# A change to a kernel

A Trainium2 kernel in raw Bass for eight cores. Each change is traced through the code before it is run; then its result is given, and at the end why.

## The inputs

From the reference program:

~~~python
D_MODEL = 2048
BATCH = 2
SEQ = 4096
DEPTH = 2
DEC_BATCH = 16
DEC_SEQ = 16
PAST_LEN = 2048
CHUNK = 64
N_MIXERS = 2
N_CONV_LAYERS = (DEPTH + 1) // 2
N_ATTN_LAYERS = DEPTH // 2
CONV_WIDTH = 31
CONV_STATE = CONV_WIDTH - 1
HEAD_DIM = 64
N_HEADS = D_MODEL // HEAD_DIM
N_KV_HEADS = N_HEADS // 8
GROUP = N_HEADS // N_KV_HEADS
QKV_DIM = (N_HEADS + 2 * N_KV_HEADS) * HEAD_DIM
WINDOW = 128
WIN_CHUNKS = WINDOW // CHUNK
BAND = WINDOW + CHUNK
N_BUCKETS = 32
MAX_DISTANCE = 128
D_FF = -(-8 * D_MODEL // (3 * 256)) * 256
EPS = 1e-6
kernel_name = "streaming_conformer_swa_sink_hybrid_step"
def setup_inputs(seed: int = 0) -> dict:
    key = jax.random.key(seed)
    ks = jax.random.split(key, 32)
    def nrm(k, shape, scale):
        return jax.random.normal(k, shape, jnp.float32) * scale
    D = D_MODEL
    return {
        "x_prompt": nrm(ks[0], (BATCH, SEQ, D), 1.0),
        "x_sample": nrm(ks[1], (DEC_BATCH, DEC_SEQ, D), 1.0),
        "c_prompt": nrm(ks[2], (BATCH, D), 1.0),
        "c_sample": nrm(ks[3], (DEC_BATCH, D), 1.0),
        "state_conv": nrm(ks[4], (N_CONV_LAYERS, DEC_BATCH, CONV_STATE, D), 0.5),
        "cache_win_k": nrm(ks[5], (N_ATTN_LAYERS, DEC_BATCH, WINDOW, N_KV_HEADS, HEAD_DIM), 1.0),
        "cache_win_v": nrm(ks[6], (N_ATTN_LAYERS, DEC_BATCH, WINDOW, N_KV_HEADS, HEAD_DIM), 1.0),
        "w_mod": nrm(ks[7], (DEPTH, D, 6 * D), 0.5 * D ** -0.5),
        "b_mod": nrm(ks[8], (DEPTH, 6 * D), 0.02),
        "norm_mix": 1.0 + nrm(ks[9], (DEPTH, D), 0.02),
        "norm_ffn": 1.0 + nrm(ks[10], (DEPTH, D), 0.02),
        "w_pw1": nrm(ks[11], (N_CONV_LAYERS, D, 2 * D), D ** -0.5),
        "b_pw1": nrm(ks[12], (N_CONV_LAYERS, 2 * D), 0.02),
        "w_dw": nrm(ks[13], (N_CONV_LAYERS, CONV_WIDTH, D), CONV_WIDTH ** -0.5),
        "b_dw": nrm(ks[14], (N_CONV_LAYERS, D), 0.02),
        "conv_ln_g": 1.0 + nrm(ks[15], (N_CONV_LAYERS, D), 0.02),
        "conv_ln_b": nrm(ks[16], (N_CONV_LAYERS, D), 0.02),
        "w_pw2": nrm(ks[17], (N_CONV_LAYERS, D, D), D ** -0.5),
        "b_pw2": nrm(ks[18], (N_CONV_LAYERS, D), 0.02),
        "w_qkv": nrm(ks[19], (N_ATTN_LAYERS, D, QKV_DIM), D ** -0.5),
        "b_qkv": nrm(ks[20], (N_ATTN_LAYERS, QKV_DIM), 0.02),
        "w_o": nrm(ks[21], (N_ATTN_LAYERS, N_HEADS * HEAD_DIM, D), (N_HEADS * HEAD_DIM) ** -0.5),
        "b_o": nrm(ks[22], (N_ATTN_LAYERS, D), 0.02),
        "attn_sinks": nrm(ks[23], (N_ATTN_LAYERS, N_HEADS), 1.0),
        "rel_bias_table": nrm(ks[24], (N_HEADS, N_BUCKETS), 0.5),
        "w_gu": nrm(ks[25], (DEPTH, D, 2 * D_FF), D ** -0.5),
        "w_down": nrm(ks[26], (DEPTH, D_FF, D), D_FF ** -0.5),
        "norm_out": 1.0 + nrm(ks[27], (D,), 0.02),
    }
~~~

## The kernel

This version passes the check below. Parts that the changes do not touch are left out, as marked.

~~~python
import numpy as np
# ... lines 2 to 8 stand in the diff
AF = mybir.ActivationFunctionType
ALU = mybir.AluOpType
D = 2048
KC = 16
DFF = 5632
NFF = 44
SEQ = 4096
NCORES = 8
# ... lines 17 to 23 stand in the diff
VO = {}
_o = 0
for _n, _c in [("bmod", 192), ("nmix", 32), ("nffn", 32), ("bpa", 16), ("bpg", 16), ("bdw", 16), ("lng", 16),
               ("lnb", 16), ("bpw2", 16), ("bq", 16), ("bkd", 4), ("bo", 16), ("nout", 16)]:
    VO[_n] = _o
    _o += _c
NVEC = _o
def t5_bucket_np(rel):
    nb = 16
    max_exact = 8
    ret = np.where(rel > 0, nb, 0)
    n = np.abs(rel)
    nf = np.maximum(n, 1).astype(np.float32)
# ... lines 37 to 45 stand in the diff
        self.sem = es.enter_context(nc.semaphore(name))
        self.n = 0
        self.last = None
        self.marked = True
        self.seen = {}
    def emit(self, inst):
        self.last = inst
        self.marked = False
        return inst
    def tick(self):
        if not self.marked:
            self.n += 1
            self.last.then_inc(self.sem, 1)
            self.marked = True
        return (self.sem, self.n)
    def wait(self, *ts):
        for t in ts:
            if t is None:
                continue
            sem, v = t
            if v <= 0:
                continue
            k = id(sem)
            if self.seen.get(k, 0) >= v:
                continue
# ... lines 71 to 77 stand in the diff
    cT = dt_in("cT", (128, KC, 3))
    flag_d = dt_in("flag", (128, 1))
    stT = dt_in("stT", (2, D, 30))
    ckT = dt_in("ckT", (2, 4, 128, 128))
# ... lines 82 to 93 stand in the diff
    wqkv = dt_in("wqkv", (10, 128, KC, 256))
    wo = dt_in("wo", (8, 128, KC, 256))
    wgu = dt_in("wgu", (88, 128, KC, 256))
    wdn = dt_in("wdn", (96, 128, GRP, 256))
    yT = dt_out("yT", (D, NQ))
    ucT = dt_out("ucT", (D, 62))
    cs_head = dt_out("cs_head", (2, D, 14))
    kp_o = dt_out("kp_o", (128, 256))
    vp_o = dt_out("vp_o", (128, 256))
# ... lines 103 to 121 stand in the diff
        CTs = sb("CTs", (128, KC, 3), F32)
        SCT = sb("SCT", (128, KC, 3), BF16)
        UFs = sb("UFs", (128, 2, 62), F32)
        ESK = sb("ESK", (1, 2, 32), BF16)
# ... lines 126 to 129 left out
        EPSC = sb("EPSC", (128, 1), F32)
        PS = [es.enter_context(nc.psum_tensor(f"ps{i}", [128, 512], F32)) for i in range(8)]
        def carve(raw, off, shape, dtype):
            n = int(np.prod(shape[1:]))
            bs = 2 if dtype == BF16 else 4
            v = raw[:, off:off + n * bs].bitcast(dtype)
            if len(shape) == 3:
                v = v.rearrange("p (a b) -> p a b", b=shape[2])
            elif len(shape) == 4:
# ... lines 139 to 145 stand in the diff
        BKVB = carve(UBraw, 33792 + 2048, (128, 512), F32)
        XP = carve(SCR, 0, (128, KC, 32), F32)
        RSTD = carve(SCR, 2048, (128, NH), F32)
        T1 = carve(SCR, 6912, (128, NH), F32)
        T1B = carve(SCR, 16640, (128, NH), F32)
        SQ = carve(SCR, 11776, (128, 2, NH), BF16)
        SG = carve(SCR, 16640, (128, 2, 512), F32)
        TMPE = carve(SCR, 20736, (128, 512), F32)
# ... lines 154 to 167 stand in the diff
        RDEN = carve(HBraw, 28672, (128, 2, 256), F32)
        OHS = carve(HBraw, 30720, (128, 255), F32)
        TBT = carve(HBraw, 31744, (128, 32), F32)
        PE = Eng(nc, nc.tensor, "s_pe", es)
        ACT = Eng(nc, nc.scalar, "s_act", es)
        DVE = Eng(nc, nc.vector, "s_dve", es)
        SP = Eng(nc, nc.sync, "s_sp", es)
        POOL = Eng(nc, nc.gpsimd, "s_pool", es)
        ld_sem = es.enter_context(nc.semaphore("ld"))
        ld2_sem = es.enter_context(nc.semaphore("ld2"))
        st_sem = es.enter_context(nc.semaphore("st"))
# ... lines 179 to 185 stand in the diff
            cnt[id(sem)] = cnt.get(id(sem), 0) + 1
            return (sem, 16 * cnt[id(sem)])
        def mm(out, lhsT, rhs, start, stop, **kw):
            return PE.emit(nc.tensor.matmul(out, lhsT=lhsT, rhs=rhs, start=start, stop=stop, **kw))
        def act(out, in_, func, **kw):
            return ACT.emit(nc.scalar.activation(out=out, in_=in_, func=func, **kw))
        def barrier():
            ts = [PE.tick(), ACT.tick(), DVE.tick()]
# ... lines 194 to 208 stand in the diff
        for b in range(16):
            wblock(f"mod0_{b}", wmod, b, KC)
# ... lines 211 to 220 stand in the diff
                wblock("kv_v", wqkv, 9, KC)
                for b in range(8):
                    wblock(f"q_{b}", wqkv, b, KC)
                for b in range(8):
                    wblock(f"wo_{b}", wo, b, KC)
            ngrp = (NFF + GRP - 1) // GRP
            for G in range(ngrp):
                j0, j1 = G * GRP, min(NFF, (G + 1) * GRP)
                for j in range(j0, j1):
                    wblock(f"gu{li}_{j}", wgu, 44 * li + j, KC)
                    if li == 0:
                        wblock(f"mod1_{j}", wmod, 48 + j, KC)
                        if j == NFF - 1:
                            for b in range(NFF, 48):
# ... lines 235 to 259 stand in the diff
        dma(SP, XP, xv[:, :, 0:32], ld_sem)
# ... lines 261 to 267 stand in the diff
            dma(SP, cs_head[b], stT[b, :, 16:30], st_sem)
        for b in range(2):
            dma(SP, ks_o[b, 0:112, :], ck[b, 16:128, :], st_sem)
            dma(SP, vs_o[b, 0:112, :], cv[b, 16:128, :], st_sem)
        DVE.wait(t_ld)
        ACT.wait(t_ld)
# ... lines 274 to 310 stand in the diff
            for (a, b_, bi) in [(0, 1152, 0), (1152, 1168, 1), (1168, 1184, 2)]:
                a2, b2 = max(lo, a + off if False else a), min(hi, b_)
                if a2 < b2:
                    out.append((a2, b2, bi))
            return out
        def rms_modulate(li, which, with_pre, part="all", banks=None):
# ... lines 317 to 319 left out
            tiles = [(c0, 512), (512, 1024), (1024, NH)]
            banks = banks or [PS[5], PS[6], PS[7]]
            for c in (range(KC) if part != "apply" else []):
# ... lines 323 to 328 left out
                PE.wait(ta)
# ... lines 330 to 332 left out
            if part != "apply":
                tp = PE.tick()
                ACT.wait(tp)
# ... lines 336 to 338 left out
                DVE.wait(ta)
# ... lines 340 to 347 left out
            DVE.wait(td)
            ACT.wait(td)
            tprev = [None, None]
            for c in range(KC):
# ... lines 352 to 357 left out
                ACT.wait(td)
                for (a, b_, bi) in SEGH:
                    a2 = max(a, c0)
                    act(HB[:, c, a2:b_], Tc[:, a2:b_], AF.Identity, scale=AM[:, c, bi:bi + 1],
                        bias=MOD[:, li, sh0 + c, bi:bi + 1])
                tprev[c % 2] = ACT.tick()
        rms_modulate.sq_free = [None, None]
        def resid_epilogue(bank, ncols, n, xlo, gsrc, bvec):
            ACT.wait(resid_epilogue.tfree)
            for (a, b_, bi) in segs(xlo, xlo + ncols):
                if bvec is None:
                    act(TMPE[:, a - xlo:b_ - xlo], bank[:, a - xlo:b_ - xlo], AF.Identity, scale=gsrc[:, n, bi:bi + 1])
                else:
                    act(TMPE[:, a - xlo:b_ - xlo], bank[:, a - xlo:b_ - xlo], AF.Identity,
                        scale=gsrc[:, n, bi:bi + 1], bias=bvec[:, n, bi:bi + 1])
            ta = ACT.tick()
            DVE.wait(ta)
            DVE.emit(nc.vector.tensor_tensor(out=X[:, n, xlo:xlo + ncols], in0=X[:, n, xlo:xlo + ncols],
                                             in1=TMPE[:, 0:ncols], op=ALU.add))
# ... lines 377 to 388 stand in the diff
                slot, bi = ring_use(f"{wname}_{b}")
                for h in range(2):
                    n = 2 * b + h
                    for (xlo, ncols) in tiles:
                        bank = PS[kk % 2]
                        PE.wait(bfree[kk % 2])
                        for k in range(KC):
                            mm(bank[:, 0:ncols], slot[:, k, 128 * h:128 * h + 128], rhs_of(k, xlo, ncols), k == 0, k == KC - 1)
                        tp = PE.tick()
                        ACT.wait(tp)
                        resid_epilogue(bank, ncols, n, xlo, MOD[:, li, gch:gch + 16, :], G1B)
                        bfree[kk % 2] = ACT.tick()
                        kk += 1
                ring_release(bi)
        def ffn(li, xlo_all, tiles):
# ... lines 404 to 411 left out
            for G in range(ngrp):
# ... lines 413 to 442 left out
                for b in range(8):
                    slot, bi = ring_use(f"dn{li}_{G}_{b}")
                    for h in range(2):
                        n = 2 * b + h
                        for (xlo, ncols) in tiles:
                            bank = PS[6 + dk % 2]
# ... lines 449 to 452 left out
                            tp = PE.tick()
                            ACT.wait(tp)
                            resid_epilogue(bank, ncols, n, xlo, MOD[:, li, gch:gch + 16, :], None)
                            dfree[dk % 2] = ACT.tick()
                            dk += 1
                    ring_release(bi)
        rms_modulate(0, 0, True, part="stats", banks=[PS[1], PS[2], PS[3]])
# ... lines 460 to 479 stand in the diff
                ba, bgt = PS[kk % 2], PS[2 + kk % 2]
                PE.wait(afree[kk % 2], gfree[kk % 2])
                for k in range(KC):
                    mm(ba[:, 0:ncols], slot[:, k, 0:128], HB[:, k, a:b_], k == 0, k == KC - 1)
                tpa = PE.tick()
                for k in range(KC):
# ... lines 486 to 641 stand in the diff
            dma(POOL, KT[:, :, 1152 + 144 * b:1152 + 144 * b + 128], ckT[b].rearrange("g p k -> p g k"), ld2_sem)
            t_c = dma(POOL, VTM[:, 18 + 2 * b, :], cv[b], ld2_sem)
        SP.wait(*tb)
        t_b = dma(SP, BKVB[:, :], bkv_d.partition_broadcast(128), ld_sem)
        tilesK = [(0, 512), (512, 512), (1024, 160)]
        slot, bi = ring_use("kv_k")
        kfree = [None, None]
        kk = 0
        def ktcol(xlo):
            return xlo if xlo < 1152 else (1280 if xlo < 1168 else 1424)
        for g in range(4):
            for (xlo, ncols) in tilesK:
                bank = PS[kk % 2]
# ... lines 655 to 660 left out
                ACT.wait(tp)
# ... lines 662 to 673 left out
        def tm_out(slot_, which, items):
            nonlocal so
            for (hcol, rows, dst) in items:
# ... lines 677 to 681 left out
                DVE.wait(tp, kv_t[so % 2])
# ... lines 683 to 686 left out
                SP.wait(td)
                kv_t[so % 2] = dma(SP, dst, KVST[0:rows, so % 2, :], kvst_sem[so % 2])
# ... lines 689 to 693 left out
        slot, bi = ring_use("kv_v")
        vfree = [None, None]
        vchunks = [(32 + 64 * i, 128 if i < 17 else 64, i) for i in range(18)] + [(32 + 1152, 16, 19), (32 + 1168, 16, 21)]
        for vi, (hcol, rows, vs) in enumerate(vchunks):
# ... lines 698 to 701 left out
            tp = PE.tick()
            DVE.wait(tp)
            DVE.emit(nc.vector.tensor_tensor(out=VTM[0:rows, vs, :], in0=bank[0:rows, 0:256], in1=BKVB[0:rows, 256:512],
                                             op=ALU.add))
            if vs < 2:
                mr = 128 if vs == 0 else 64
                tq = DVE.tick()
                DVE.wait(tq)
                DVE.emit(nc.vector.tensor_scalar_mul(out=VTM[0:mr, vs, :], in0=VTM[0:mr, vs, :], scalar1=FLAG[0:mr, 0:1]))
            vfree[vi % 2] = DVE.tick()
        tm_out(slot, 1, [(32 + 1024, 64, vp_o[0:64, :]), (32 + 1088, 64, vp_o[64:128, :]),
# ... lines 713 to 719 stand in the diff
        for b in range(8):
            slot, bi = ring_use(f"q_{b}")
            for h in range(2):
                n = 2 * b + h
                for (xlo, ncols) in tilesQ:
                    bank = PS[kk % 2]
# ... lines 726 to 729 left out
                    tp = PE.tick()
                    ACT.wait(tp)
                    act(QT[:, n, xlo - 128:xlo - 128 + ncols], bank[:, 0:ncols], AF.Identity,
                        bias=VTs[:, VO["bq"] + n:VO["bq"] + n + 1])
                    qfree[kk % 2] = ACT.tick()
# ... lines 735 to 741 stand in the diff
        t3 = dma(SP, ES64[:, :], sinks_d.partition_broadcast(128), ld_sem)
        ACT.wait(t3)
        act(ES64[:, :], ES64[:, :], AF.Exp)
        ta = ACT.tick()
        DVE.wait(ta)
# ... lines 747 to 754 left out
        barrier()
        for kt, (j0, nj) in enumerate([(0, 128), (128, 64)]):
# ... lines 757 to 760 left out
            DVE.wait(tp)
# ... lines 762 to 768 left out
            PE.wait(td)
        barrier()
# ... lines 771 to 776 left out
        for g in range(4):
            DVE.wait(PE.tick())
            for par in range(2):
                for b3 in range(3):
                    DVE.emit(nc.vector.tensor_copy(
                        out=PT[64:65, 3 * par + b3, 256:512].rearrange("o (a q) -> o a q", q=64),
# ... lines 783 to 789 stand in the diff
                qcol, nq, keys, par = its[i]
                b3 = (gi + i) % 3
                pp = slice(64 * par, 64 * par + 64)
                bS = PS[b3]
                PE.wait(sfree[b3])
                for kt, (kcol, vs, nk, msk) in enumerate(keys):
                    mm(bS[0:nk, 256 * kt:256 * kt + 4 * nq], KT[pp, g, kcol:kcol + nk], QT[pp, 4 * g:4 * g + 4, qcol:qcol + nq],
                       True, True, tile_position=(64 * par, 0))
# ... lines 798 to 812 left out
            def S_exp(i):
# ... lines 814 to 816 left out
                ACT.wait(st[("b", i)], ptfree.get(pb))
# ... lines 818 to 844 left out
            def PV_ln(i):
# ... lines 846 to 850 left out
                if nq == 64:
                    ACT.wait(tp, ofree[b2])
                    act(RDEN[pp, b2, 0:4 * nq], bO[pp, 256:256 + 4 * nq], AF.Ln)
                else:
                    DVE.wait(tp, ofree[b2])
# ... lines 856 to 863 left out
                ACT.wait(ta)
# ... lines 865 to 882 left out
            for i in range(n_it):
# ... lines 884 to 887 left out
                    S_bias(i + 2)
                PV_ln(i)
                PV_mult(i)
                if nxt:
# ... lines 892 to 907 stand in the diff
        for c in range(KC):
            ACT.wait(sqf[c % 2])
            act(SQ[:, c % 2, 32:NH], X[:, c, :], AF.Square)
            ta = ACT.tick()
            PE.wait(ta)
# ... lines 913 to 915 left out
        tp = PE.tick()
        ACT.wait(tp)
        for ti, (a, n_) in enumerate(tilesF):
            act(RSTD[:, 32 + a:32 + a + n_], banks[ti][:, 0:n_], AF.Sqrt, bias=EPSC[:, 0:1], scale=1.0 / D)
        ta = ACT.tick()
        DVE.wait(ta)
        DVE.emit(nc.vector.reciprocal(out=RSTD[:, 160:NH], in_=RSTD[:, 160:NH]))
        td = DVE.tick()
        barrier()
        YS = carve(SCR, 11776, (128, 2, NQ), F32)
        y_t = [None, None]
        for c in range(KC):
# ... lines 928 to 932 left out
            SP.wait(td)
            y_t[c % 2] = dma(SP, yT[128 * c:128 * c + 128, :], YS[:, c % 2, :], yst_sem[c % 2])
        SP.wait(y_t[0], y_t[1], uf_t[0], uf_t[1], kv_t[0], kv_t[1], (st_sem, 16 * cnt[id(st_sem)]))
    return nc
_NC_CACHE = {}
def _host_inputs(inp):
# ... lines 939 to 946 left out
    b_qkv = f(inp["b_qkv"])[0]
    b_pw1 = f(inp["b_pw1"])[0]
    bkd = np.stack([np.concatenate([b_qkv[2048 + 64 * g:2048 + 64 * g + 64]] * 2) for g in range(4)])
    rows = [f(inp["b_mod"]).reshape(192, 128), f(inp["norm_mix"]).reshape(32, 128), f(inp["norm_ffn"]).reshape(32, 128),
            b_pw1[:D].reshape(16, 128), b_pw1[D:].reshape(16, 128), f(inp["b_dw"]).reshape(16, 128),
            f(inp["conv_ln_g"]).reshape(16, 128), f(inp["conv_ln_b"]).reshape(16, 128), f(inp["b_pw2"]).reshape(16, 128),
            b_qkv[:2048].reshape(16, 128), bkd, f(inp["b_o"]).reshape(16, 128), f(inp["norm_out"]).reshape(16, 128)]
# ... lines 954 to 960 stand in the diff
    ohrel[bk, np.arange(255)] = 1.0
    def tile_w(W, nl):
        N = W.shape[1]
        return np.ascontiguousarray(W.reshape(nl, KC, 128, N // 256, 256).transpose(0, 3, 2, 1, 4).reshape(nl * (N // 256), 128, KC, 256))
    w_dn = f(inp["w_down"])
    wdn_t = np.zeros((2, 6, 8, 128, GRP, 256), np.float32)
    for li in range(2):
        for G in range(6):
            j0, j1 = G * GRP, min(NFF, (G + 1) * GRP)
            blk = w_dn[li, j0 * 128:j1 * 128, :].reshape(j1 - j0, 128, 8, 256)
# ... lines 971 to 979 stand in the diff
    }
    maps = []
    for i in range(NCORES):
# ... lines 983 to 985 left out
        lo = t0 - 160
# ... lines 987 to 997 left out
        kk = ckc[2 * i:2 * i + 2]
# ... lines 999 to 1039 left out
~~~

## The check

Each version is built for the chip and then run in the instruction-level simulator with its race detector on. The run must end, and the outputs must be finite and agree with the reference within bounds. A version can fail by a data race, a semaphore race, a deadlock, NaN or inf, wrong values, a read of memory that it has not written, or a refusal by the build. The simulator fills memory that was never written with NaN and refuses most reads of bytes that still belong to an earlier tile.

## Change 1, to the kernel above

~~~diff
--- before.py
+++ after.py
@@ -2,7 +2,7 @@
 import concourse.bass as bass
 import concourse.mybir as mybir
 from concourse.bass_utils import run_bass_kernel_spmd
-from contextlib import ExitStack, suppress
+from contextlib import ExitStack
 F32 = mybir.dt.float32
 BF16 = mybir.dt.bfloat16
 U8 = mybir.dt.uint8
@@ -17,7 +17,8 @@
 EPS = 1e-6
 NX = 1184
 NH = 1216
-NU = 1276
+NU = 1280
+NS = 4
 NQ = 1056
 NKT = 1440
 GRP = 8
@@ -37,9 +38,6 @@
     large = max_exact + (np.log(nf / max_exact) / np.float32(np.log(128 / max_exact)) * (nb - max_exact)).astype(np.int32)
     large = np.minimum(large, nb - 1)
     return ret + np.where(n < max_exact, n, large)
-STOP = None
-class _StopBuild(Exception):
-    pass
 class Eng:
     def __init__(self, nc, eng, name, es):
         self.e = eng
@@ -71,7 +69,7 @@
             self.e.wait_ge(sem, v)
             self.seen[k] = v
 def build_nc():
-    nc = bass.Bass("TRN2", target_bir_lowering=False)
+    nc = bass.Bass("TRN2", target_bir_lowering=False, dynamic_dma_scratch_size=8192)
     dt_in = lambda n, s: nc.dram_tensor(n, list(s), F32, kind="ExternalInput").ap()
     dt_out = lambda n, s: nc.dram_tensor(n, list(s), F32, kind="ExternalOutput").ap()
     xT = dt_in("xT", (D, NH))
@@ -82,12 +80,12 @@
     ck = dt_in("ck", (2, 128, 256))
     cv = dt_in("cv", (2, 128, 256))
     vecsT = dt_in("vecsT", (128, NVEC))
-    wdwT = dt_in("wdwT", (128, 31 * 16))
+    wdwP = dt_in("wdwP", (128, 512))
     bkv_d = dt_in("bkv", (1, 512))
     ohrel = dt_in("ohrel", (32, 255))
     tableT = dt_in("tableT", (32, 32))
     sinks_d = dt_in("sinks", (1, 32))
-    identf = dt_in("identf", (128, 128))
+    m4_d = dt_in("m4", (128, 32))
     wmod = dt_in("wmod", (96, 128, KC, 256))
     wpw1 = dt_in("wpw1", (16, 128, KC, 256))
     wpw2 = dt_in("wpw2", (8, 128, KC, 256))
@@ -103,19 +101,20 @@
     ks_o = dt_out("ks_o", (2, 128, 256))
     vs_o = dt_out("vs_o", (2, 128, 256))
     es = ExitStack()
-    with es, suppress(_StopBuild):
+    with es:
         sb = lambda n, s, d: es.enter_context(nc.sbuf_tensor(n, list(s), d))
         X = sb("X", (128, KC, NX), F32)
         HBraw = sb("HBraw", (128, KC * NH * 2), U8)
-        UBraw = sb("UBraw", (128, KC * NU * 2), U8)
-        RING = sb("RING", (128, 3, KC, 256), BF16)
+        UBraw = sb("UBraw", (128, KC * NX * 2), U8)
+        RING = sb("RING", (128, NS, KC, 256), BF16)
         SCR = sb("SCR", (128, 23808), U8)
         VTs = sb("VTs", (128, NVEC), F32)
         MOD = sb("MOD", (128, 2, 96, 3), F32)
         AM = sb("AM", (128, KC, 3), F32)
         G1B = sb("G1B", (128, KC, 3), F32)
-        IDB = sb("IDB", (128, 128), BF16)
-        IDF = sb("IDF", (128, 128), F32)
+        M4F = sb("M4F", (128, 32), F32)
+        M4 = sb("M4", (128, 32), BF16)
+        ONESF = sb("ONESF", (128, 128), F32)
         ONESB = sb("ONESB", (128, 128), BF16)
         FLAG = sb("FLAG", (128, 1), F32)
         FLAGB = sb("FLAGB", (128, 64), BF16)
@@ -139,7 +138,10 @@
                 v = v.rearrange("p (a b c) -> p a b c", b=shape[2], c=shape[3])
             return v
         HB = carve(HBraw, 0, (128, KC, NH), BF16)
-        UB = carve(UBraw, 0, (128, KC, NU), BF16)
+        U = carve(UBraw, 0, (128, 2, NU), BF16)
+        U4 = carve(UBraw, 5120, (128, 2, 4, NU), BF16)
+        STB = carve(UBraw, 25600, (128, KC, 60), BF16)
+        ZS = carve(UBraw, 0, (128, KC, NX), BF16)
         QT = carve(UBraw, 0, (128, KC, NQ), BF16)
         ACTR = carve(UBraw, 0, (128, 16, NX), BF16)
         KVST = carve(UBraw, 33792, (128, 2, 256), F32)
@@ -154,14 +156,14 @@
         KT = carve(SCR, 0, (128, 4, NKT), BF16)
         VTM = carve(SCR, 11520, (128, 22, 256), BF16)
         YST = carve(SCR, 0, (128, 2, NQ), F32)
-        Z = carve(HBraw, 0, (128, KC, 416), F32)
-        ZB = carve(HBraw, 26624, (128, 2, 416), BF16)
-        ZSQ = carve(HBraw, 28288, (128, 2, 416), BF16)
-        MEAN = carve(SCR, 0, (128, 416), F32)
-        MSQ = carve(SCR, 1664, (128, 416), F32)
-        RSC = carve(SCR, 3328, (128, 416), F32)
-        WDW = carve(SCR, 4992, (128, 31, 16), F32)
-        DG = carve(SCR, 7168, (128, 2, 31, 128), BF16)
+        Z = X
+        ACCZ = carve(SCR, 0, (128, NX), F32)
+        ACC2 = carve(SCR, 4736, (128, NX), F32)
+        SQT = carve(SCR, 9472, (128, 2, 416), F32)
+        TMP2 = carve(SCR, 9472, (128, 2, 512), F32)
+        DG = carve(SCR, 13568, (128, 2, 32, 32), BF16)
+        SGC = carve(SCR, 17664, (128, 2, 512), F32)
+        WP = carve(SCR, 21760, (128, 512), F32)
         BIAS = carve(HBraw, 0, (128, 4, 2, 512), F32)
         PT = carve(HBraw, 16384, (128, 6, 512), BF16)
         SS = carve(HBraw, 22528, (128, 3, 512), F32)
@@ -179,7 +181,8 @@
         kvst_sem = [es.enter_context(nc.semaphore(f"kvst{i}")) for i in range(2)]
         uf_sem = [es.enter_context(nc.semaphore(f"uf{i}")) for i in range(2)]
         yst_sem = [es.enter_context(nc.semaphore(f"yst{i}")) for i in range(2)]
-        slot_sem = [es.enter_context(nc.semaphore(f"slot{i}")) for i in range(3)]
+        slot_sem = [es.enter_context(nc.semaphore(f"slot{i}")) for i in range(NS)]
+        xr_sem = [[es.enter_context(nc.semaphore(f"xr{t}_{q}")) for q in range(4)] for t in range(3)]
         cnt = {}
         def dma(engw, out, in_, sem):
             engw.e.dma_start(out=out, in_=in_).then_inc(sem, 16)
@@ -194,15 +197,6 @@
             for e in (PE, ACT, DVE):
                 e.wait(*ts)
             return ts
-        def checkpoint(stage):
-            if STOP == stage:
-                barrier()
-                SP.wait(PE.tick(), ACT.tick(), DVE.tick())
-                POOL.wait(PE.tick())
-                for sem in [st_sem, ld_sem, ld2_sem] + uf_sem + kvst_sem + yst_sem + slot_sem:
-                    if cnt.get(id(sem)):
-                        SP.wait((sem, 16 * cnt[id(sem)]))
-                raise _StopBuild()
         plan = []
         def wblock(name, Wt, blk, nk):
             plan.append((name, nk, 256, Wt[blk, :, 0:nk, :]))
@@ -211,10 +205,14 @@
         for c in range(16):
             wblock(f"pw1_{c}", wpw1, c, KC)
             wblock(f"mod0_{16 + c}", wmod, 16 + c, KC)
-        for b in range(32, 48):
-            wblock(f"mod0_{b}", wmod, b, KC)
+            if c % 2 == 1:
+                wblock(f"mod0_{32 + c // 2}", wmod, 32 + c // 2, KC)
         for b in range(8):
             wblock(f"pw2_{b}", wpw2, b, KC)
+            if b >= 3:
+                wblock(f"mod0_{37 + b}", wmod, 37 + b, KC)
+        for b in range(45, 48):
+            wblock(f"mod0_{b}", wmod, b, KC)
         for li in range(2):
             if li == 1:
                 wblock("kv_k", wqkv, 8, KC)
@@ -235,25 +233,22 @@
                                 wblock(f"mod1_{b}", wmod, 48 + b, KC)
                 for b in range(8):
                     wblock(f"dn{li}_{G}_{b}", wdn, (li * 6 + G) * 8 + b, j1 - j0)
-        ring = {"next_pf": 0, "next_use": 0, "free": [None, None, None], "load": {}, "hold": None}
-        def ring_prefetch(i):
-            name, nk, ncols, src = plan[i]
-            s = i % 3
-            POOL.wait(ring["free"][s])
-            if ring["hold"] is not None and name == "kv_k":
-                POOL.wait(*ring["hold"])
-            ring["load"][i] = dma(POOL, RING[:, s, 0:nk, 0:ncols], src, slot_sem[s])
+        ring = {"use": 0, "load": {}}
+        def ring_prefetch(i, after=None):
+            if i < len(plan):
+                name, nk, ncols, src = plan[i]
+                POOL.wait(after)
+                ring["load"][i] = dma(POOL, RING[:, i % NS, 0:nk, 0:ncols], src, slot_sem[i % NS])
         def ring_use(name):
-            i = ring["next_use"]
+            i = ring["use"]
             assert plan[i][0] == name, (plan[i][0], name)
-            while ring["next_pf"] <= min(i + 2, len(plan) - 1):
-                ring_prefetch(ring["next_pf"])
-                ring["next_pf"] += 1
             PE.wait(ring["load"][i])
-            ring["next_use"] += 1
-            return RING[:, i % 3], i
+            ring["use"] += 1
+            return RING[:, i % NS], i
         def ring_release(i):
-            ring["free"][i % 3] = PE.tick()
+            ring_prefetch(i + NS, PE.tick())
+        for i in range(NS):
+            ring_prefetch(i)
         xv = xT.rearrange("(c p) t -> p c t", p=128)
         for q in range(4):
             dma(SP, X[:, 4 * q:4 * q + 4, :], xv[:, 4 * q:4 * q + 4, 32:NH], ld_sem)
@@ -261,7 +256,8 @@
         dma(SP, CTs[:], cT, ld_sem)
         dma(SP, FLAG[:], flag_d, ld_sem)
         dma(SP, VTs[:], vecsT, ld_sem)
-        dma(SP, IDF[:], identf, ld_sem)
+        dma(SP, M4F[:], m4_d, ld_sem)
+        dma(SP, WP, wdwP, ld_sem)
         t_ld = (ld_sem, 16 * cnt[id(ld_sem)])
         stv = stT.rearrange("b (c p) w -> b p c w", p=128)
         for b in range(2):
@@ -274,37 +270,31 @@
         DVE.emit(nc.vector.memset(ONESB[:], 1.0))
         DVE.emit(nc.vector.memset(ONE1[:], 1.0))
         DVE.emit(nc.vector.memset(EPSC[:], EPS))
-        DVE.emit(nc.vector.tensor_copy(out=IDB[:], in_=IDF[:]))
+        DVE.emit(nc.vector.memset(ONESF[:], 1.0))
+        DVE.emit(nc.vector.tensor_copy(out=M4[:], in_=M4F[:]))
         DVE.emit(nc.vector.tensor_copy(out=FLAGB[:], in_=FLAG[:, 0:1].to_broadcast([128, 64])))
         DVE.emit(nc.vector.memset(FLAGH[64:128, :], 1.0))
         DVE.emit(nc.vector.tensor_copy(out=FLAGH[0:64, :], in_=FLAG[0:64, 0:1].to_broadcast([64, 64])))
         act(SCT[:], CTs[:], AF.Silu)
         barrier()
-        checkpoint(0)
-        def mod_block(li, b, pbase=4, defer=False):
+        def mod_block(li, b, pbase=4, nb=2):
             slot, bi = ring_use(f"mod{li}_{b}")
-            bank = PS[pbase + (mod_block.k % 2)]
-            PE.wait(mod_block.free[mod_block.k % 2])
+            bk = pbase + mod_k[0] % nb
+            bank = PS[bk]
+            PE.wait(mod_free[bk])
             for h in range(2):
                 for k in range(KC):
                     mm(bank[:, 4 * h:4 * h + 3], slot[:, k, 128 * h:128 * h + 128], SCT[:, k, :], k == 0, k == KC - 1)
             ring_release(bi)
-            tp = PE.tick()
-            kslot = mod_block.k % 2
-            mod_block.k += 1
-            def evac():
-                DVE.wait(tp)
-                for h in range(2):
-                    n = 2 * b + h
-                    DVE.emit(nc.vector.tensor_scalar_add(out=MOD[:, li, n, :], in0=bank[:, 4 * h:4 * h + 3],
-                                                         scalar1=VTs[:, VO["bmod"] + 96 * li + n:VO["bmod"] + 96 * li + n + 1]))
-                mod_block.free[kslot] = DVE.tick()
-            if defer:
-                return evac
-            evac()
-            return None
-        mod_block.k = 0
-        mod_block.free = [None, None]
+            mod_k[0] += 1
+            DVE.wait(PE.tick())
+            for h in range(2):
+                n = 2 * b + h
+                DVE.emit(nc.vector.tensor_scalar_add(out=MOD[:, li, n, :], in0=bank[:, 4 * h:4 * h + 3],
+                                                     scalar1=VTs[:, VO["bmod"] + 96 * li + n:VO["bmod"] + 96 * li + n + 1]))
+            mod_free[bk] = DVE.tick()
+        mod_k = [0]
+        mod_free = [None] * 8
         SEGH = [(0, 1184, 0), (1184, 1200, 1), (1200, 1216, 2)]
         def segs(lo, hi, off=0):
             out = []
@@ -377,12 +367,13 @@
             resid_epilogue.tfree = DVE.tick()
             return resid_epilogue.tfree
         resid_epilogue.tfree = None
-        def proj_resid(wname, rhs_of, tiles, gch, bname, li):
+        def set_gb(bname, li, gch):
             for n in range(KC):
                 DVE.emit(nc.vector.tensor_scalar_mul(out=G1B[:, n, :], in0=MOD[:, li, gch + n, :],
                                                      scalar1=VTs[:, VO[bname] + n:VO[bname] + n + 1]))
-            tg = DVE.tick()
-            ACT.wait(tg)
+            ACT.wait(DVE.tick())
+        def proj_resid(wname, rhs_of, tiles, gch, bname, li):
+            set_gb(bname, li, gch)
             bfree = [None, None]
             kk = 0
             for b in range(8):
@@ -460,20 +451,29 @@
         for b in range(16):
             mod_block(0, b)
         barrier()
-        checkpoint(1)
         rms_modulate(0, 0, True, part="apply")
         barrier()
-        checkpoint(2)
         t_st = None
         for b in range(2):
-            t_st = dma(POOL, UB[:, :, 1184 + 46 * b:1184 + 46 * b + 30], stv[b], ld2_sem)
+            t_st = dma(POOL, STB[:, :, 30 * b:30 * b + 30], stv[b], ld2_sem)
+        DVE.wait(t_st)
+        DVE.emit(nc.vector.memset(U[:, :, 1276:NU], 0.0))
         tiles1 = [(0, 512), (512, 1024), (1024, NH)]
+        ctiles = [(0, 384), (384, 384), (768, 416)]
+        UL = NU - 24
         afree = [None, None]
         gfree = [None, None]
         sgfree = [None, None]
         uf_t = [None, None]
+        cfree = [None, None, None]
+        sqfree = [None, None]
+        u4_t = {}
+        conv_t = {}
+        ncv = 0
         kk = 0
-        for c in range(KC):
+        def pw1_chunk(c):
+            nonlocal kk
+            cb = c % 2
             slot, bi = ring_use(f"pw1_{c}")
             for (a, b_) in tiles1:
                 ncols = b_ - a
@@ -486,156 +486,194 @@
                     mm(bgt[:, 0:ncols], slot[:, k, 128:256], HB[:, k, a:b_], k == 0, k == KC - 1)
                 tpg = PE.tick()
                 ACT.wait(tpg, sgfree[kk % 2])
-                act(SG[:, kk % 2, 0:ncols], bgt[:, 0:ncols], AF.Sigmoid, bias=VTs[:, VO["bpg"] + c:VO["bpg"] + c + 1])
+                act(SGC[:, kk % 2, 0:ncols], bgt[:, 0:ncols], AF.Sigmoid, bias=VTs[:, VO["bpg"] + c:VO["bpg"] + c + 1])
                 gfree[kk % 2] = ACT.tick()
                 DVE.wait(gfree[kk % 2], tpa)
                 ba_s = VTs[:, VO["bpa"] + c:VO["bpa"] + c + 1]
                 def glu(out, lo, hi):
                     DVE.emit(nc.vector.scalar_tensor_tensor(out=out, in0=ba[:, lo:hi], scalar=ba_s,
-                                                            in1=SG[:, kk % 2, lo:hi], op0=ALU.add, op1=ALU.mult))
+                                                            in1=SGC[:, kk % 2, lo:hi], op0=ALU.add, op1=ALU.mult))
                 if a < 1024:
-                    glu(UB[:, c, a:b_], 0, ncols)
+                    glu(U[:, cb, a:b_], 0, ncols)
                 else:
-                    glu(UB[:, c, 1024:1184], 0, 160)
-                    glu(UB[:, c, 1214:1230], 160, 176)
-                    glu(UB[:, c, 1260:1276], 176, 192)
-                    DVE.wait(uf_t[c % 2])
-                    glu(UFs[:, c % 2, 0:30], 130, 160)
-                    glu(UFs[:, c % 2, 30:62], 160, 192)
-                    tu = DVE.tick()
-                    SP.wait(tu)
-                    uf_t[c % 2] = dma(SP, ucT[128 * c:128 * c + 128, :], UFs[:, c % 2, :], uf_sem[c % 2])
+                    glu(U[:, cb, 1024:1184], 0, 160)
+                    glu(U[:, cb, 1214:1230], 160, 176)
+                    glu(U[:, cb, 1260:1276], 176, 192)
+                    DVE.wait(uf_t[cb])
+                    glu(UFs[:, cb, 0:30], 130, 160)
+                    glu(UFs[:, cb, 30:62], 160, 192)
                 afree[kk % 2] = DVE.tick()
                 sgfree[kk % 2] = afree[kk % 2]
                 if a == 0:
                     DVE.wait(afree[kk % 2])
-                    DVE.emit(nc.vector.tensor_scalar_mul(out=UB[:, c, 0:160], in0=UB[:, c, 0:160], scalar1=FLAG[:, 0:1]))
+                    DVE.emit(nc.vector.tensor_scalar_mul(out=U[:, cb, 0:160], in0=U[:, cb, 0:160], scalar1=FLAG[:, 0:1]))
                 kk += 1
+            SP.wait(afree[(kk - 1) % 2])
+            uf_t[cb] = dma(SP, ucT[128 * c:128 * c + 128, :], UFs[:, cb, :], uf_sem[cb])
             ring_release(bi)
-            mod_block(0, 16 + c)
-        DVE.wait(t_st)
-        barrier()
-        checkpoint(3)
-        SP.wait(PE.tick(), ACT.tick(), DVE.tick())
-        tw = dma(SP, WDW, wdwT.rearrange("p (w c) -> p w c", c=16), ld_sem)
-        DVE.wait(tw)
-        ACT.wait(tw)
-        ctiles = [(0, 384), (384, 384), (768, 416)]
-        units = [(zlo, zn, c) for (zlo, zn) in ctiles for c in range(KC)]
-        dgfree = [None, None]
-        cfree = [None, None, None, None]
-        zdone = [None] * KC
-        zbfree = [None, None]
-        conv_t = {}
-        st_read = [None]
-        NDV = 26
-        def emit_conv(u):
-            zlo, zn, c = units[u]
-            b = u % 2
-            samp = zn > 384
-            DVE.wait(dgfree[b])
-            ACT.wait(dgfree[b])
-            DVE.emit(nc.vector.tensor_tensor(out=DG[:, b, 0:NDV, :], in0=IDB[:].unsqueeze(1).to_broadcast([128, NDV, 128]),
-                                             in1=WDW[:, 0:NDV, c:c + 1].to_broadcast([128, NDV, 128]), op=ALU.mult))
-            td = DVE.tick()
-            for w in range(NDV, 31):
-                act(DG[:, b, w, :], IDB[:], AF.Identity, scale=WDW[:, w, c:c + 1])
-            ta = ACT.tick()
-            bank = PS[u % 4]
-            PE.wait(td, ta, cfree[u % 4])
-            for w in range(31):
-                mm(bank[:, 0:384], DG[:, b, w, :], UB[:, c, zlo + 2 + w:zlo + 2 + w + 384], w == 0, w == 30)
-            if samp:
-                for w in range(31):
-                    mm(bank[:, 384:416], DG[:, b, w, :],
-                       UB[:, c, 1184:1276].rearrange("p (b t) -> p b t", t=46)[:, :, w:w + 16], w == 0, w == 30)
-            conv_t[u] = PE.tick()
-            dgfree[b] = conv_t[u]
-        def emit_post(u):
-            zlo, zn, c = units[u]
-            b = u % 2
-            bank = PS[u % 4]
-            bdw = VTs[:, VO["bdw"] + c:VO["bdw"] + c + 1]
-            ACT.wait(conv_t[u], zdone[c])
-            act(Z[:, c, 0:zn], bank[:, 0:zn], AF.Identity, bias=bdw)
-            tz = ACT.tick()
-            cfree[u % 4] = tz
-            DVE.wait(tz, zbfree[b])
-            DVE.emit(nc.vector.tensor_copy(out=ZB[:, b, 0:zn], in_=Z[:, c, 0:zn]))
-            td = DVE.tick()
-            ACT.wait(tz, zbfree[b])
-            act(ZSQ[:, b, 0:zn], Z[:, c, 0:zn], AF.Square)
-            ta = ACT.tick()
-            PE.wait(td, ta)
-            if c == 0:
-                PE.wait(st_read[0])
-            mm(PS[4][:, 0:zn], ONESB[:], ZB[:, b, 0:zn], c == 0, c == KC - 1)
-            mm(PS[5][:, 0:zn], ONESB[:], ZSQ[:, b, 0:zn], c == 0, c == KC - 1)
-            zbfree[b] = PE.tick()
-            if c != KC - 1:
-                return
-            ts = zbfree[b]
-            DVE.wait(ts)
-            DVE.emit(nc.vector.tensor_scalar_mul(out=MEAN[:, 0:zn], in0=PS[4][:, 0:zn], scalar1=1.0 / D))
-            t1_ = DVE.tick()
-            DVE.wait(t1_)
-            DVE.emit(nc.vector.tensor_tensor(out=MSQ[:, 0:zn], in0=MEAN[:, 0:zn], in1=MEAN[:, 0:zn], op=ALU.mult))
-            t2_ = DVE.tick()
-            DVE.wait(t2_)
-            DVE.emit(nc.vector.scalar_tensor_tensor(out=RSC[:, 0:zn], in0=PS[5][:, 0:zn], scalar=1.0 / D, in1=MSQ[:, 0:zn],
+        def shift_chunk(c):
+            cb = c % 2
+            DVE.emit(nc.vector.tensor_copy(out=U[:, cb, 1184:1276].rearrange("p (b t) -> p b t", t=46)[:, :, 0:30],
+                                           in_=STB[:, c, :].rearrange("p (b t) -> p b t", t=30)))
+            DVE.wait(DVE.tick(), conv_t.get((c - 2, 2)))
+            for j in range(4):
+                for s in range(4):
+                    DVE.emit(nc.vector.tensor_copy(out=U4[32 * s:32 * s + 32, cb, j, 0:UL],
+                                                   in_=U[32 * j:32 * j + 32, cb, 8 * s:8 * s + UL]))
+            DVE.emit(nc.vector.tensor_tensor(out=DG[:, cb, :, :], in0=M4[:].unsqueeze(1).to_broadcast([128, 32, 32]),
+                                             in1=WP[:, 32 * c:32 * c + 32].unsqueeze(2).to_broadcast([128, 32, 32]),
+                                             op=ALU.mult))
+            u4_t[c] = DVE.tick()
+        def conv_chunk(c):
+            nonlocal ncv
+            cb = c % 2
+            PE.wait(u4_t[c])
+            for t, (zlo, zn) in enumerate(ctiles):
+                bank = PS[4 + t]
+                PE.wait(cfree[t])
+                for q in range(8):
+                    for j in range(4):
+                        mm(bank[32 * j:32 * j + 32, 0:384], DG[:, cb, 8 * j + q, :], U4[:, cb, j, zlo + 2 + q:zlo + 386 + q],
+                           q == 0, q == 7, tile_position=(0, 32 * j))
+                if zn > 384:
+                    for q in range(8):
+                        for j in range(4):
+                            mm(bank[32 * j:32 * j + 32, 384:416], DG[:, cb, 8 * j + q, :],
+                               U4[:, cb, j, 1184:1276].rearrange("p (b t) -> p b t", t=46)[:, :, q:q + 16],
+                               q == 0, q == 7, tile_position=(0, 32 * j))
+                conv_t[c, t] = PE.tick()
+                bdw = VTs[:, VO["bdw"] + c:VO["bdw"] + c + 1]
+                ACT.wait(conv_t[c, t], sqfree[ncv % 2])
+                act(Z[:, c, zlo:zlo + zn], bank[:, 0:zn], AF.Identity, bias=bdw)
+                act(SQT[:, ncv % 2, 0:zn], bank[:, 0:zn], AF.Square, bias=bdw)
+                cfree[t] = ACT.tick()
+                DVE.wait(cfree[t])
+                if c == 0:
+                    DVE.emit(nc.vector.tensor_copy(out=ACCZ[:, zlo:zlo + zn], in_=Z[:, c, zlo:zlo + zn]))
+                    DVE.emit(nc.vector.tensor_copy(out=ACC2[:, zlo:zlo + zn], in_=SQT[:, ncv % 2, 0:zn]))
+                else:
+                    DVE.emit(nc.vector.tensor_tensor(out=ACCZ[:, zlo:zlo + zn], in0=ACCZ[:, zlo:zlo + zn],
+                                                     in1=Z[:, c, zlo:zlo + zn], op=ALU.add))
+                    DVE.emit(nc.vector.tensor_tensor(out=ACC2[:, zlo:zlo + zn], in0=ACC2[:, zlo:zlo + zn],
+                                                     in1=SQT[:, ncv % 2, 0:zn], op=ALU.add))
+                sqfree[ncv % 2] = DVE.tick()
+                ncv += 1
+        for c in range(KC):
+            pw1_chunk(c)
+            mod_block(0, 16 + c, pbase=7, nb=1)
+            shift_chunk(c)
+            if c > 0:
+                conv_chunk(c - 1)
+            if c % 2 == 1:
+                mod_block(0, 32 + c // 2, pbase=7, nb=1)
+        conv_chunk(KC - 1)
+        t_acc = DVE.tick()
+        PE.wait(t_acc)
+        stfree = None
+        ap_t = {}
+        rs_t = [None] * 3
+        for t, (zlo, zn) in enumerate(ctiles):
+            PE.wait(stfree)
+            mm(PS[0][:, 0:zn], ONESF[:], ACCZ[:, zlo:zlo + zn], True, True)
+            mm(PS[1][:, 0:zn], ONESF[:], ACC2[:, zlo:zlo + zn], True, True)
+            tp = PE.tick()
+            mean, rs, msq = ACCZ[:, zlo:zlo + zn], ACC2[:, zlo:zlo + zn], SQT[:, t % 2, 0:zn]
+            DVE.wait(tp)
+            DVE.emit(nc.vector.tensor_scalar_mul(out=mean, in0=PS[0][:, 0:zn], scalar1=1.0 / D))
+            DVE.wait(DVE.tick())
+            DVE.emit(nc.vector.tensor_tensor(out=msq, in0=mean, in1=mean, op=ALU.mult))
+            DVE.wait(DVE.tick())
+            DVE.emit(nc.vector.scalar_tensor_tensor(out=rs, in0=PS[1][:, 0:zn], scalar=1.0 / D, in1=msq,
                                                     op0=ALU.mult, op1=ALU.subtract))
-            t3_ = DVE.tick()
-            st_read[0] = t3_
-            ACT.wait(t3_)
-            act(RSC[:, 0:zn], RSC[:, 0:zn], AF.Sqrt, bias=EPSC[:, 0:1], scale=1.0)
-            t4_ = ACT.tick()
-            DVE.wait(t4_)
-            DVE.emit(nc.vector.reciprocal(out=RSC[:, 0:zn], in_=RSC[:, 0:zn]))
-            t5_ = DVE.tick()
-            DVE.wait(t5_)
-            for cc in range(KC):
-                DVE.emit(nc.vector.tensor_tensor(out=Z[:, cc, 0:zn], in0=Z[:, cc, 0:zn], in1=MEAN[:, 0:zn], op=ALU.subtract))
-                tq = DVE.tick()
-                DVE.wait(tq)
-                DVE.emit(nc.vector.tensor_tensor(out=Z[:, cc, 0:zn], in0=Z[:, cc, 0:zn], in1=RSC[:, 0:zn], op=ALU.mult))
-                tq = DVE.tick()
-                ACT.wait(tq)
-                act(UB[:, cc, zlo:zlo + zn], Z[:, cc, 0:zn], AF.Silu, scale=VTs[:, VO["lng"] + cc:VO["lng"] + cc + 1],
-                    bias=VTs[:, VO["lnb"] + cc:VO["lnb"] + cc + 1])
-                zdone[cc] = ACT.tick()
-        emit_conv(0)
-        nmod = 32
-        pending = None
-        for u in range(len(units)):
-            if u + 1 < len(units):
-                emit_conv(u + 1)
-            if pending is not None:
-                pending()
-                pending = None
-            emit_post(u)
-            if u % 2 == 1 and nmod < 48:
-                pending = mod_block(0, nmod, pbase=6, defer=True)
-                nmod += 1
-        if pending is not None:
-            pending()
-        while nmod < 48:
-            mod_block(0, nmod, pbase=6)
-            nmod += 1
-        barrier()
-        checkpoint(4)
+            stfree = DVE.tick()
+            ACT.wait(stfree)
+            act(rs, rs, AF.Ln, bias=EPSC[:, 0:1])
+            ACT.wait(ACT.tick())
+            act(rs, rs, AF.Exp, scale=-0.5)
+            rs_t[t] = ACT.tick()
+        set_gb("bpw2", 0, 32)
+        xr_t = {}
+        def ln_apply(t, c):
+            zlo, zn = ctiles[t]
+            z = Z[:, c, zlo:zlo + zn]
+            DVE.wait(rs_t[t])
+            DVE.emit(nc.vector.tensor_tensor(out=z, in0=z, in1=ACCZ[:, zlo:zlo + zn], op=ALU.subtract))
+            DVE.wait(DVE.tick())
+            DVE.emit(nc.vector.tensor_tensor(out=z, in0=z, in1=ACC2[:, zlo:zlo + zn], op=ALU.mult))
+            ACT.wait(DVE.tick())
+            act(ZS[:, c, zlo:zlo + zn], z, AF.Silu, scale=VTs[:, VO["lng"] + c:VO["lng"] + c + 1],
+                bias=VTs[:, VO["lnb"] + c:VO["lnb"] + c + 1])
+            ap_t[t, c] = ACT.tick()
+            SP.wait(ap_t[t, c])
+            xr_t[t, c // 4] = dma(SP, X[:, c, zlo:zlo + zn], xv[:, c, 32 + zlo:32 + zlo + zn], xr_sem[t][c // 4])
+        pbank = [None] * 8
+        pk = [2]
+        xep = [None, None]
+        ek = [0]
+        def pw2_epilogue(t, n, bk, tp):
+            zlo, zn = ctiles[t]
+            e = ek[0] % 2
+            ek[0] += 1
+            ACT.wait(tp, xep[e])
+            for (a, b_, bi) in segs(zlo, zlo + zn):
+                act(TMP2[:, e, a - zlo:b_ - zlo], PS[bk][:, a - zlo:b_ - zlo], AF.Identity,
+                    scale=MOD[:, 0, 32 + n, bi:bi + 1], bias=G1B[:, n, bi:bi + 1])
+            pbank[bk] = ACT.tick()
+            DVE.wait(pbank[bk], xr_t[t, n // 4])
+            DVE.emit(nc.vector.tensor_tensor(out=X[:, n, zlo:zlo + zn], in0=X[:, n, zlo:zlo + zn],
+                                             in1=TMP2[:, e, 0:zn], op=ALU.add))
+            xep[e] = DVE.tick()
+        blocks = [ring_use(f"pw2_{b}") for b in range(3)]
+        done = []
+        for t, (zlo, zn) in enumerate(ctiles):
+            now = []
+            for n in range(6):
+                now.append(pk[0] % 8)
+                pk[0] += 1
+            for c in range(KC):
+                ln_apply(t, c)
+                if c < len(done):
+                    pw2_epilogue(*done[c])
+                PE.wait(ap_t[t, c])
+                for n in range(6):
+                    if c == 0:
+                        PE.wait(pbank[now[n]])
+                    mm(PS[now[n]][:, 0:zn], blocks[n // 2][0][:, c, 128 * (n % 2):128 * (n % 2) + 128],
+                       ZS[:, c, zlo:zlo + zn], c == 0, c == KC - 1)
+                    if c == KC - 1:
+                        now[n] = (t, n, now[n], PE.tick())
+            done = now
+        for slot, bi in blocks:
+            ring_release(bi)
+        for args in done:
+            pw2_epilogue(*args)
+        for b in range(3, 8):
+            slot, bi = ring_use(f"pw2_{b}")
+            for n in (2 * b, 2 * b + 1):
+                for t, (zlo, zn) in enumerate(ctiles):
+                    bk = pk[0] % 8
+                    if bk == 7:
+                        pk[0] += 1
+                        bk = 0
+                    pk[0] += 1
+                    PE.wait(pbank[bk])
+                    for k in range(KC):
+                        mm(PS[bk][:, 0:zn], slot[:, k, 128 * (n % 2):128 * (n % 2) + 128], ZS[:, k, zlo:zlo + zn],
+                           k == 0, k == KC - 1)
+                    pw2_epilogue(t, n, bk, PE.tick())
+            ring_release(bi)
+            PE.wait(pbank[7])
+            mod_block(0, 37 + b, pbase=7, nb=1)
+        for b in range(45, 48):
+            mod_block(0, b, pbase=7, nb=1)
+        barrier()
         tilesX = [(0, 512), (512, 512), (1024, 160)]
-        proj_resid("pw2", lambda k, xlo, n_: UB[:, k, xlo:xlo + n_], tilesX, 32, "bpw2", 0)
-        barrier()
-        checkpoint(5)
         rms_modulate(0, 1, False)
         barrier()
         ffn(0, 0, tilesX)
         barrier()
-        checkpoint(6)
         rms_modulate(1, 0, False)
         tb = barrier()
-        checkpoint(7)
-        ring["hold"] = tb
         POOL.wait(*tb)
         t_c = None
         for b in range(2):
@@ -713,7 +751,6 @@
                          (32 + 1152, 16, vs_o[0, 112:128, :]), (32 + 1168, 16, vs_o[1, 112:128, :])])
         ring_release(bi)
         barrier()
-        checkpoint(8)
         tilesQ = [(128, 352), (480, 352), (832, 352)]
         qfree = [None, None]
         kk = 0
@@ -735,7 +772,6 @@
                     kk += 1
             ring_release(bi)
         barrier()
-        checkpoint(9)
         SP.wait(PE.tick(), ACT.tick(), DVE.tick())
         t1 = dma(SP, OHS[0:32, :], ohrel, ld_sem)
         t2 = dma(SP, TBT[0:32, :], tableT, ld_sem)
@@ -783,7 +819,6 @@
                         in_=ES64[64:65, 8 * g + par:8 * g + 8:2].unsqueeze(2).to_broadcast([1, 4, 64])))
             tsk = DVE.tick()
             PE.wait(tsk)
-            checkpoint(50)
             its = [(qcol, nq, keys, par) for (qcol, nq, keys) in qblocks for par in range(2)]
             st = {}
             def S_mm(i):
@@ -892,16 +927,13 @@
                     S_exp(i + 2)
             gi += n_it
         barrier()
-        checkpoint(10)
         proj_resid("wo", lambda k, xlo, n_: QT[:, k, xlo - 128:xlo - 128 + n_], tilesQ, 32, "bo", 1)
         barrier()
-        checkpoint(11)
         rms_modulate(1, 1, False)
         barrier()
         DVE.wait(kv_t[0], kv_t[1])
         ffn(1, 128, tilesQ)
         barrier()
-        checkpoint(12)
         tilesF = [(128, 512), (640, 512), (1152, 32)]
         banks = [PS[5], PS[6], PS[7]]
         sqf = [None, None]
@@ -954,7 +986,9 @@
     vecs = np.concatenate(rows, axis=0)
     assert vecs.shape[0] == NVEC
     vecsT = np.ascontiguousarray(vecs.T)
-    wdwT = np.ascontiguousarray(f(inp["w_dw"])[0].reshape(31, 16, 128).transpose(2, 0, 1).reshape(128, 31 * 16))
+    wd = np.zeros((32, D), np.float32)
+    wd[:31] = f(inp["w_dw"])[0]
+    wdwP = np.ascontiguousarray(wd.reshape(4, 8, 16, 4, 32).transpose(0, 4, 2, 3, 1).reshape(128, 512))
     rel = np.arange(255) - 191
     bk = t5_bucket_np(rel)
     ohrel = np.zeros((32, 255), np.float32)
@@ -971,9 +1005,9 @@
             wdn_t[li, G, :, :, 0:j1 - j0, :] = blk.transpose(2, 1, 0, 3)
     wdn_t = wdn_t.reshape(96, 128, GRP, 256)
     shared = {
-        "vecsT": vecsT, "wdwT": wdwT, "bkv": np.ascontiguousarray(b_qkv[2048:].reshape(1, 512)), "ohrel": ohrel,
+        "vecsT": vecsT, "wdwP": wdwP, "bkv": np.ascontiguousarray(b_qkv[2048:].reshape(1, 512)), "ohrel": ohrel,
         "tableT": np.ascontiguousarray(f(inp["rel_bias_table"]).T), "sinks": f(inp["attn_sinks"]).reshape(1, 32),
-        "identf": np.eye(128, dtype=np.float32),
+        "m4": np.tile(np.eye(32, dtype=np.float32), (4, 1)),
         "wmod": tile_w(f(inp["w_mod"]).reshape(2 * D, 6 * D), 2),
         "wpw1": tile_w(wpw1, 1), "wpw2": tile_w(f(inp["w_pw2"])[0], 1), "wqkv": tile_w(f(inp["w_qkv"])[0], 1),
         "wo": tile_w(f(inp["w_o"])[0], 1), "wgu": tile_w(wgu.reshape(2 * D, 2 * DFF), 2), "wdn": wdn_t,
~~~

### Trace

1. The diff in order.
- Constants and class: `suppress`, `STOP` and the checkpoints go. `NU` is 1280, `NS` is 4. The DMA scratch is set to 8192.
- Inputs: `wdwP` and `m4` replace `wdwT` and `identf`.
- SBUF: `UBraw` shrinks to KC*NX*2, `RING` gets 4 slots, and `M4F`, `M4`, `ONESF` are new. New carves are `U`, `U4`, `STB`, `ZS`, `ACCZ`, `ACC2`, `SQT`, `TMP2`, `DG`, `SGC`, `WP`; `Z = X`.
- Semaphores: four `slot_sem`, twelve `xr_sem`.
- Ring: the plan is reordered, the prefetch moves into `ring_release`, and the hold goes.
- `mod_block`: free ticks are kept per bank; `set_gb` is split out.
- Conv phase: pw1 on banks 0-3, conv on banks 4-6 with four column tiles, mod on bank 7, LN sums on DVE.
- LN and pw2 are fused: banks come from `pk`, X is reloaded by DMA, and epilogues are delayed.
- Host: packing of `wdwP` and `m4`.

2. Space. Printed tensors after the change, in bytes per partition: X 75776, HBraw 38912, UBraw 37888, RING 32768, SCR 23808, VTs 404*4 = 1616, MOD 2304, AM and G1B 384, M4F, M4 and ONESF 704, ONESB 256, FLAG and FLAGB 132, CTs, SCT, UFs, ESK and EPSC 916. The sum is 215464. The Trainium skill gives 224 KiB active less a 16 KiB descriptor scratch. With 8192 of scratch the limit is about 221,000, which leaves about 5,500. The old sum was 210280 under about 212,800, which left about 2,500 and held all unprinted tensors. They fit again.

3. Carves. `U` takes 0-5120, `U4` 5120-25600 and `STB` 25600-27520, all inside 37888. `BKVB` ends at 35840+2048 = 37888, exactly the end. In SCR: ACCZ 0-4736, ACC2 to 9472, SQT to 12800, TMP2 9472-13568, DG to 17664, SGC to 21760, WP to 23808. WP is loaded at the start. The early users T1B (to 21504) and XP, RSTD, T1, SQ (to 16640) stay below 21760, and TMPE at 20736 is used only after the conv. WP survives.

4. Ring. Four prefetches are issued up front, and release i issues i+4 after `PE.tick()`. The plan order pw1_0, mod0_16, pw1_1, mod0_17, mod0_32 matches the uses. At the end, pw2_0..2, pw2_3, mod0_40 up to pw2_7, mod0_44, then 45-47 matches too. Holding three pw2 blocks leaves pw2_3 in the fourth slot, so no cycle forms. Each slot semaphore has one load in flight, since the next load waits for PE, which waited on the previous one.

5. Conv arithmetic. `U4[32s+i, j, x] = U[32j+i, 8s+x]`, and WP row 32s+i, column 32c+8j+q holds tap w = 8s+q. Summing over s and q gives U at zlo+2+w, as before. Tap 31 has weight 0 but needs finite data: the highest main index is 1160+24 = 1184, written from STB; the highest sample index is 1252+24 = 1276, covered by `memset(U[:, :, 1276:NU], 0.0)`. The copy reads up to 24+1256 = 1280, the end of U. All 1280 columns have a writer.

6. Are four groups open in one bank safe? They write `bank[32 * j:32 * j + 32]`, and the Trainium skill's PSUM page says groups in different quadrants are independent. The sample group starts after the 384-column group has finished, and a start clears bits but not data. These are column tiles, not row tiles, so the concurrent-write hazard does not apply.

7. Orders in the conv loop. `shift_chunk(c)` waits on its own tick before reading U, and on `conv_t.get((c - 2, 2))` before rewriting U4 and DG. PE waits `u4_t[c]` and `cfree[t]`; ACT waits `sqfree` before SQT. DVE rewriting U in chunk c+2 follows PE's wait on `u4_t[c]` through `gfree`. UFs is protected by `uf_t[cb]`. Partition-shifted copies have one input, and the DG product has both inputs starting at partition 0, so the different-quadrant hang does not arise.

8. LN statistics. `PE.wait(t_acc)` covers the last DVE sums and older reads of banks 0 and 1. Each next t waits `stfree`, taken after DVE read both banks. Mean and rs overwrite ACCZ and ACC2 only after `tp`. Ln then Exp with scale -0.5 gives the reciprocal root. ZS overlays U4: ACT has already waited for the last conv and for later DVE ticks. This closes.

9. X reload. Z overwrote X, and `xT` still holds the residual. SP waits `ap_t[t, c]`, after both DVE passes and the Silu. Each `xr_sem[t][q]` gets four DMAs and is waited at 64, the full total, by epilogues that run only after that tile's c loop. This closes.

10. Are pw2 banks freed before reuse? `pk = [2]`. For t=0, `now` is 2,3,4,5,6,7 and `done` is empty. At the end of t=0, `done[n]` carries banks 2..7. For t=1, pk starts at 8, so `now` is 0,1,2,3,4,5.
At t=1, c=0 the code runs `ln_apply(1, 0)`, then `pw2_epilogue(*done[0])`, which sets `pbank[2]`. Then, under `if c == 0: PE.wait(pbank[now[n]])`, the six banks are checked. Banks 0 and 1 are None and really free, and bank 2 has its tick. Bank 3 belongs to `done[1]`, whose epilogue is emitted only at c=1, so `pbank[3]` is still None and `wait` skips None. Banks 4 and 5 are the same, with `done[2]` and `done[3]` at c=2 and c=3.

11. Does another wait order these? Before writing bank 3, PE has waited on `ap_t[1, 0]` and `pbank[2]`. Both are ACT ticks earlier than the ACT read of bank 3 in `done[1]`'s epilogue. That epilogue waits `tp`, the t=0 PE tick, which the new matmul does not precede. So `mm(PS[3][:, 0:zn], ..., c == 0, ...)` overwrites tile 0's finished sum while ACT's read of it stands behind `ln_apply(1, 1)`. Nothing orders the pair. On a likely schedule the read even comes after the start matmul or beside it, which also makes a bank collision.

12. t=2: `now` is 6,7,0,1,2,3 and `done` holds 0..5. At c=0 only bank 0 has its new epilogue. `pbank[1]` is None, and `pbank[2]` and `pbank[3]` hold the t=0 ticks, already stale. This is the same fault.

13. Remaining places. For b>=3 every earlier epilogue has been emitted before the matmuls, bank 7 is skipped, and `PE.wait(pbank[7])` guards the mod block. TMP2 alternates under `xep`. `ffn`'s own calls of `mod_block` are left out, so they are not judged.

14. Weighing. The one firm fault is the unordered PE write against the ACT read of banks 3, 4, 5 at t=1 and of banks 1, 2, 3 at t=2. It exists on every schedule, because the waits are fixed when the program is built. Wrong values would follow, but the race detector should report it first. The forecast is a data race on PSUM.

Verdict before the run: it fails with a data race (chance of passing: 4 in 100).

### Result

The version failed with a data race.

~~~text
PsumBankConflict: PSUM bank conflict (core 0): Activation READ(ps3) and the earlier PE WRITE(ps3) both use PSUM bank 3, partitions 0-31, and nothing orders them: the earlier instruction is PE instruction #5018 and engine Activation is only synchronized with PE instructions through #5010.
Prior Instruction I-6908 :  PE Matmult out=[dt.float32@ps3_set:[[512, 128], [1, 384]]] in=[dt.bfloat16@UBraw_set+384:[[18944, 128], [1, 384]], dt.bfloat16@RING_set+4224:[[16384, 128], [1, 128]]] start_tensor_calc=True stop_tensor_calc=False tile_size=(128, 128) tile_position=(0, 0) 
Current Instruction I-6919 : ACT Activation out=[dt.float32@SCR_set+2880:[[5952, 128], [1, 384]]] in=[dt.float32@ps3_set:[[512, 128], [1, 384]], dt.float32@G1B_set+3:[[48, 128], [1, 1]], dt.float32@MOD_set+99:[[576, 128], [1, 1]], 0] func=ActivationFunctionType.Identity  update:S[s_act]++1
~~~

## Trying a fix

Steps 10 and 11 found it: ps3 is `done[1]`'s bank, read with G1B+3, against tile 1's start matmul on UBraw+384, PE #5018, while ACT is synchronized through #5010. Step 12's repeat needs the same cure: the four epilogues whose banks are reused must precede the `pbank` waits.

~~~diff
--- before.py
+++ after.py
@@ -633,6 +633,6 @@
             for c in range(KC):
                 ln_apply(t, c)
-                if c < len(done):
-                    pw2_epilogue(*done[c])
+                for args in (done[:4] if c == 0 else done[max(c, 4):c + 1]):
+                    pw2_epilogue(*args)
                 PE.wait(ap_t[t, c])
                 for n in range(6):
~~~

At t=1 banks 2 to 5, and at t=2 banks 0 to 3, now get fresh ACT ticks before PE waits on them. The two delayed epilogues use banks 6 and 7, then 4 and 5, which the running tile does not write. Each epilogue still runs once, and waits on finished matmuls, issued reloads and the `xep` tick of an earlier epilogue, so no cycle forms. The remaining risk is a later fault that this one hid, mainly in left-out lines or values. Chance of passing: 85 in 100.

The patched version passed the check.

The pass confirms that emitting the four epilogues at c=0 supplies the missing order (three of them moved; `done[0]` already stood there), and that no later fault stops the check; the patched version was not run on a chip. The patch cures the fault. It gives up spreading `done[1]` to `done[3]` over c=1 to 3 of the next tile's matmuls, while `done[4]` and `done[5]` stay delayed. Tiles 1 and 2 shared one edit, so neither part was tested alone.

## Why change 1 failed

The deciding rule, from the code, is that a wait binds only a tick recorded when it is emitted: `wait` skips None, and an older tick says nothing of a later read. Before the change, `proj_resid` emitted each epilogue and set `bfree` before that bank's next `PE.wait`. The Trainium skill's PSUM page asks for order by bank and quadrant. On a chip the start matmul may overwrite an unread sum, and an overlap raises `PSUM_COLLISION` with wrong data.

The trace in hindsight. Steps 10 and 11 decided it, and they hold: the wait on the bank is emitted before the epilogue that records its tick. The recount gives 215464 bytes, banks 2-7, 0-5 and 6,7,0,1,2,3, and 64 per `xr_sem`.

Step 12 names the same fault at t=2, in banks 1, 2 and 3; no run shows it separately. The patched version does not have it, since the epilogues of the four reused banks now precede the c=0 waits at both tiles, and the two still delayed read banks that the running tile does not write.

The patched version also settles, for the checker, the doubts about space, the ring, the taps, the X reload and the column tiles. Step 2 leaned on unprinted tensors through the old headroom, and step 13 left `ffn` unjudged because its lines are left out.

To carry over. When epilogues are delayed into the next tile's loop and banks rotate, check for each bank whose last sum is still to be read that the wait before its next write binds the tick of that read, and not None or a tick left from an earlier use, or that another wait already orders the read first. None is right for a bank with no such read, as for banks 0 and 1 at t=1.
